# Ordering the first retention score write on VectorE against the scratch memory it reuses

A Trainium2 kernel in raw Bass, reviewed for correctness before it was run.

## The reference

~~~python
import jax, jax.numpy as jnp
from jax import lax
import numpy as np
D_MODEL = 1024
BATCH = 1
SEQ = 256
DEPTH = 1
MEM_LEN = 256
EPS = 1e-5
NEG = -1e30
RET_HEADS = 4
RET_DK = 64
RET_DV = 128
RET_CHUNK = 128
MOBA_HEADS = 8
MOBA_HD = 64
MOBA_BLOCK = 256
MOBA_TOPK = 3
MOBA_QCHUNK = 32
MEM_HEADS = 4
MEM_HD = 128
N_BRANCH = 3
N_EXPERTS = 32
TOP_K = 4
D_FF = D_MODEL
SWIGLU_LIMIT = 7.0
SWIGLU_ALPHA = 1.702
MOE_BLOCK = 256
RET_Q = RET_HEADS * RET_DK
RET_V = RET_HEADS * RET_DV
MOBA_W = MOBA_HEADS * MOBA_HD
MEM_W = MEM_HEADS * MEM_HD
IN_SPLITS = (RET_Q, RET_Q, RET_V, RET_V, MOBA_W, MOBA_W, MOBA_W, MEM_W, N_BRANCH * D_MODEL)
D_IN = sum(IN_SPLITS)
SPLIT_POINTS = tuple(int(v) for v in np.cumsum(IN_SPLITS)[:-1])
kernel_name = "hybrid_retention_moba_memory_moe"
def rms_norm(x, g):
    xf = x.astype(jnp.float32)
    y = xf * lax.rsqrt(jnp.mean(xf * xf, axis=-1, keepdims=True) + EPS)
    return (y * g.astype(jnp.float32)).astype(x.dtype)
def retention(q, k, v):
    B, S, H, dk = q.shape
    dv = v.shape[-1]
    C = RET_CHUNK
    nc = S // C
    log_g = jnp.log1p(-jnp.exp2(-5.0 - jnp.arange(H, dtype=jnp.float32)))
    i = jnp.arange(C, dtype=jnp.float32)
    diff = i[:, None] - i[None, :]
    decay_in = jnp.where(diff >= 0, jnp.exp(jnp.maximum(diff, 0.0)[None] * log_g[:, None, None]), 0.0).astype(q.dtype)
    decay_k = jnp.exp((C - 1 - i)[:, None] * log_g[None, :]).astype(q.dtype)
    decay_q = jnp.exp((i + 1)[:, None] * log_g[None, :]).astype(q.dtype)
    decay_chunk = jnp.exp(C * log_g).astype(v.dtype)
    qc = q.reshape(B, nc, C, H, dk)
    kc = k.reshape(B, nc, C, H, dk)
    vc = v.reshape(B, nc, C, H, dv)
    scores = jnp.einsum("bnihd,bnjhd->bnhij", qc, kc) * decay_in
    intra = jnp.einsum("bnhij,bnjhe->bnihe", scores, vc)
    upd = jnp.einsum("bnjhd,bnjhe->nbhde", kc * decay_k[:, :, None], vc)
    def step(state, u):
        return decay_chunk[None, :, None, None] * state + u, state
    _, prev = lax.scan(step, jnp.zeros((B, H, dk, dv), v.dtype), upd)
    cross = jnp.einsum("bnihd,nbhde->bnihe", qc * decay_q[:, :, None], prev)
    return (intra + cross).reshape(B, S, H, dv)
def moba_attention(q, k, v):
    B, H, S, d = q.shape
    BS = MOBA_BLOCK
    QC = MOBA_QCHUNK
    nb = -(-S // BS)
    n_sel = min(MOBA_TOPK, nb)
    pad = ((0, 0), (0, 0), (0, nb * BS - S), (0, 0))
    kb = jnp.pad(k, pad).reshape(B, H, nb, BS, d)
    vb = jnp.pad(v, pad).reshape(B, H, nb, BS, d)
    k_mean = jnp.mean(kb.astype(jnp.float32), axis=3)
    q_blk = jnp.arange(S) // BS
    gate = jnp.einsum("bhsd,bhnd->bhsn", q.astype(jnp.float32), k_mean)
    past = jnp.arange(nb)[None, :] < q_blk[:, None]
    gate = jnp.where(past, gate, -jnp.inf)
    _, idx = lax.top_k(gate, n_sel)
    valid = idx < q_blk[:, None]
    slopes = jnp.exp2(-8.0 * (jnp.arange(H, dtype=jnp.float32) + 1.0) / H)
    scale = d ** -0.5
    nq = S // QC
    q_ch = q.reshape(B, H, nq, QC, d).transpose(2, 0, 1, 3, 4)
    idx_ch = idx.reshape(B, H, nq, QC, n_sel).transpose(2, 0, 1, 3, 4)
    valid_ch = valid.reshape(B, H, nq, QC, n_sel).transpose(2, 0, 1, 3, 4)
    starts = jnp.arange(nq, dtype=jnp.int32) * QC
    bi = jnp.arange(B)[:, None, None, None]
    hi = jnp.arange(H)[None, :, None, None]
    kpos = jnp.arange(BS)
    def chunk(args):
        qc, idc, vld, start = args
        t = start + jnp.arange(QC)
        bid = start // BS
        k_own = lax.dynamic_index_in_dim(kb, bid, axis=2, keepdims=False)
        v_own = lax.dynamic_index_in_dim(vb, bid, axis=2, keepdims=False)
        dist_own = (t[:, None] - (bid * BS + kpos)[None, :]).astype(jnp.float32)
        sc_own = jnp.einsum("bhqd,bhkd->bhqk", qc, k_own).astype(jnp.float32) * scale - slopes[:, None, None] * dist_own
        sc_own = jnp.where(dist_own >= 0, sc_own, NEG)
        k_sel = kb[bi, hi, idc]
        v_sel = vb[bi, hi, idc]
        dist_sel = (t[None, None, :, None, None] - (idc[..., None] * BS + kpos)).astype(jnp.float32)
        sc_sel = jnp.einsum("bhqd,bhqjkd->bhqjk", qc, k_sel).astype(jnp.float32) * scale - slopes[None, :, None, None, None] * dist_sel
        sc_sel = jnp.where(vld[..., None], sc_sel, NEG)
        sc = jnp.concatenate([sc_own, sc_sel.reshape(B, H, QC, n_sel * BS)], axis=-1)
        p = jax.nn.softmax(sc, axis=-1).astype(v.dtype)
        p_own = p[..., :BS]
        p_sel = p[..., BS:].reshape(B, H, QC, n_sel, BS)
        return jnp.einsum("bhqk,bhkd->bhqd", p_own, v_own) + jnp.einsum("bhqjk,bhqjkd->bhqd", p_sel, v_sel)
    out = lax.map(chunk, (q_ch, idx_ch, valid_ch, starts))
    return out.transpose(1, 0, 3, 2, 4).reshape(B, S, H * d)
def hybrid_mixer(x, mem, g_mix, w_in, b_gate, g_ret_out, g_moba_q, g_moba_k, g_mem, w_mem_kv, g_mem_q, g_mem_k, w_br_ret, w_br_moba, w_br_mem, w_out):
    B, S, D = x.shape
    h = rms_norm(x, g_mix)
    rq, rk, rv, rg, mq, mk, mv, cq, gl = jnp.split(h @ w_in, SPLIT_POINTS, axis=-1)
    o_ret = retention(rq.reshape(B, S, RET_HEADS, RET_DK), rk.reshape(B, S, RET_HEADS, RET_DK) * (RET_DK ** -0.5), rv.reshape(B, S, RET_HEADS, RET_DV))
    o_ret = (rms_norm(o_ret, g_ret_out) * jax.nn.silu(rg.reshape(B, S, RET_HEADS, RET_DV))).reshape(B, S, RET_V)
    qm = rms_norm(mq.reshape(B, S, MOBA_HEADS, MOBA_HD), g_moba_q).transpose(0, 2, 1, 3)
    km = rms_norm(mk.reshape(B, S, MOBA_HEADS, MOBA_HD), g_moba_k).transpose(0, 2, 1, 3)
    vm = mv.reshape(B, S, MOBA_HEADS, MOBA_HD).transpose(0, 2, 1, 3)
    o_moba = moba_attention(qm, km, vm)
    M = mem.shape[1]
    mk_, mv_ = jnp.split(rms_norm(mem, g_mem) @ w_mem_kv, 2, axis=-1)
    qc = rms_norm(cq.reshape(B, S, MEM_HEADS, MEM_HD), g_mem_q)
    kc = rms_norm(mk_.reshape(B, M, MEM_HEADS, MEM_HD), g_mem_k)
    vc = mv_.reshape(B, M, MEM_HEADS, MEM_HD)
    sc = jnp.einsum("bshd,bmhd->bhsm", qc, kc).astype(jnp.float32) * (MEM_HD ** -0.5)
    p = jax.nn.softmax(sc, axis=-1).astype(vc.dtype)
    o_mem = jnp.einsum("bhsm,bmhd->bshd", p, vc).reshape(B, S, MEM_W)
    gates = jax.nn.sigmoid((gl + b_gate).astype(jnp.float32)).astype(x.dtype).reshape(B, S, N_BRANCH, D)
    y = gates[:, :, 0] * (o_ret @ w_br_ret) + gates[:, :, 1] * (o_moba @ w_br_moba) + gates[:, :, 2] * (o_mem @ w_br_mem)
    return x + y @ w_out
def moe_ffn(x, g_ffn, w_router, b_router, w_mlp1, b_mlp1, w_mlp2, b_mlp2):
    B, S, D = x.shape
    N = B * S
    xt = rms_norm(x, g_ffn).reshape(N, D)
    logits = (xt @ w_router + b_router).astype(jnp.float32)
    top_v, top_e = lax.top_k(logits, TOP_K)
    wts = jax.nn.softmax(top_v, axis=-1).astype(x.dtype)
    P = N * TOP_K
    T = MOE_BLOCK
    e_flat = top_e.reshape(P)
    tok_flat = jnp.arange(P, dtype=jnp.int32) // TOP_K
    w_flat = wts.reshape(P)
    order = jnp.argsort(e_flat)
    e_sorted = e_flat[order]
    tok_sorted = tok_flat[order]
    w_sorted = w_flat[order]
    counts = jnp.bincount(e_flat, length=N_EXPERTS)
    starts = jnp.cumsum(counts) - counts
    padded = ((counts + T - 1) // T) * T
    pad_ends = jnp.cumsum(padded)
    pad_starts = pad_ends - padded
    dest = pad_starts[e_sorted] + (jnp.arange(P) - starts[e_sorted])
    NB = -(-P // T) + N_EXPERTS
    R = NB * T
    slot_tok = jnp.full((R,), N, dtype=jnp.int32).at[dest].set(tok_sorted)
    slot_w = jnp.zeros((R,), x.dtype).at[dest].set(w_sorted)
    block_e = jnp.minimum(jnp.searchsorted(pad_ends, jnp.arange(NB) * T, side="right"), N_EXPERTS - 1)
    x_pad = jnp.concatenate([xt, jnp.zeros((1, D), xt.dtype)], axis=0)
    xb = x_pad[slot_tok].reshape(NB, T, D)
    def expert_block(args):
        xblk, e = args
        hdn = xblk @ w_mlp1[e] + b_mlp1[e]
        x_glu = jnp.minimum(hdn[:, ::2], SWIGLU_LIMIT)
        x_lin = jnp.clip(hdn[:, 1::2], -SWIGLU_LIMIT, SWIGLU_LIMIT)
        act = x_glu * jax.nn.sigmoid(SWIGLU_ALPHA * x_glu) * (x_lin + 1.0)
        return act @ w_mlp2[e] + b_mlp2[e]
    yb = lax.map(expert_block, (xb, block_e)).reshape(R, D) * slot_w[:, None]
    y = jnp.zeros((N + 1, D), x.dtype).at[slot_tok].add(yb)[:N]
    return x + y.reshape(B, S, D)
def setup_inputs(seed: int = 0) -> dict:
    key = jax.random.key(seed)
    ks = jax.random.split(key, 24)
    f32 = jnp.float32
    def nrm(k, shape, fan_in):
        return jax.random.normal(k, shape, f32) * (fan_in ** -0.5)
    def gain(k, shape):
        return 1.0 + 0.02 * jax.random.normal(k, shape, f32)
    L = DEPTH
    return {
        "x": jax.random.normal(ks[0], (BATCH, SEQ, D_MODEL), f32),
        "mem": jax.random.normal(ks[1], (BATCH, MEM_LEN, D_MODEL), f32),
        "g_mix": gain(ks[2], (L, D_MODEL)),
        "w_in": nrm(ks[3], (L, D_MODEL, D_IN), D_MODEL),
        "b_gate": 0.01 * jax.random.normal(ks[4], (L, N_BRANCH * D_MODEL), f32),
        "g_ret_out": gain(ks[5], (L, RET_DV)),
        "g_moba_q": gain(ks[6], (L, MOBA_HD)),
        "g_moba_k": gain(ks[7], (L, MOBA_HD)),
        "g_mem": gain(ks[8], (L, D_MODEL)),
        "w_mem_kv": nrm(ks[9], (L, D_MODEL, 2 * MEM_W), D_MODEL),
        "g_mem_q": gain(ks[10], (L, MEM_HD)),
        "g_mem_k": gain(ks[11], (L, MEM_HD)),
        "w_br_ret": nrm(ks[12], (L, RET_V, D_MODEL), RET_V),
        "w_br_moba": nrm(ks[13], (L, MOBA_W, D_MODEL), MOBA_W),
        "w_br_mem": nrm(ks[14], (L, MEM_W, D_MODEL), MEM_W),
        "w_out": nrm(ks[15], (L, D_MODEL, D_MODEL), D_MODEL),
        "g_ffn": gain(ks[16], (L, D_MODEL)),
        "w_router": nrm(ks[17], (L, D_MODEL, N_EXPERTS), D_MODEL),
        "b_router": 0.01 * jax.random.normal(ks[18], (L, N_EXPERTS), f32),
        "w_mlp1": nrm(ks[19], (L, N_EXPERTS, D_MODEL, 2 * D_FF), D_MODEL),
        "b_mlp1": 0.01 * jax.random.normal(ks[20], (L, N_EXPERTS, 2 * D_FF), f32),
        "w_mlp2": nrm(ks[21], (L, N_EXPERTS, D_FF, D_MODEL), D_FF),
        "b_mlp2": 0.01 * jax.random.normal(ks[22], (L, N_EXPERTS, D_MODEL), f32),
    }
def reference(x, mem, g_mix, w_in, b_gate, g_ret_out, g_moba_q, g_moba_k, g_mem, w_mem_kv, g_mem_q, g_mem_k, w_br_ret, w_br_moba, w_br_mem, w_out, g_ffn, w_router, b_router, w_mlp1, b_mlp1, w_mlp2, b_mlp2):
    for l in range(DEPTH):
        x = hybrid_mixer(x, mem, g_mix[l], w_in[l], b_gate[l], g_ret_out[l], g_moba_q[l], g_moba_k[l], g_mem[l], w_mem_kv[l], g_mem_q[l], g_mem_k[l], w_br_ret[l], w_br_moba[l], w_br_mem[l], w_out[l])
        x = moe_ffn(x, g_ffn[l], w_router[l], b_router[l], w_mlp1[l], b_mlp1[l], w_mlp2[l], b_mlp2[l])
    return x
_drawn_inputs = setup_inputs
def setup_inputs(seed=0):
    import zlib
    import numpy as np
    out = dict(_drawn_inputs(seed))
    spreads = {}
    factors = {'b_gate': 3.87,
     'g_moba_q': 11.473,
     'g_moba_k': 2.851,
     'g_mem': 4.56,
     'g_mem_q': 2.995,
     'g_mem_k': 2.812,
     'b_mlp1': 21.599,
     'b_mlp2': 24.789,
     'g_ret_out': 5.028,
     'b_router': 3.814,
     'g_ffn': 2.829}
    for name, (base, spread) in spreads.items():
        noise = np.random.default_rng([zlib.crc32(name.encode()), seed]).standard_normal(out[name].shape)
        drawn = base * np.exp(spread * noise) if base else spread * noise
        out[name] = __import__('jax').numpy.asarray(drawn.astype(out[name].dtype))
    for name, factor in factors.items():
        out[name] = (out[name] * factor).astype(out[name].dtype)
    return out
~~~

## The kernel before

This version failed with a data race:

~~~text
RaceCondition: Single-core race (core 0)
WRITE(PTs) without proper synchronization with prior op READ(PTs) which is DVE instruction #24, but this WRITE is only synchronized with DVE instructions through #21.
Prior Instruction I-1558 : DVE TensorTensor wait:S[hTh_done]>=2 out=[dt.float32r@mTl_set:[[2048, 128], [1, 2048]]] in=[dt.float32@PTs_set:[[2048, 128], [1, 2048]], dt.float32@mTh_set:[[2048, 128], [1, 2048]]] op=AluOpType.subtract  update:S[hTl_done]++1
Current Instruction I-1565 : DVE TensorTensor wait:S[table_in]>=32 out=[dt.float32@PTs_set:[[2048, 128], [1, 384]]] in=[dt.float32@PS_set+2048:[[4096, 128], [1, 384]], dt.float32@gates_set+4608:[[6144, 128], [1, 384]]] op=AluOpType.mult  update:S[bank_read0]++1
~~~

Parts that the change does not touch are left out, as marked.

~~~python
import concourse.bass as bass
from concourse import mybir
from contextlib import ExitStack
F32 = mybir.dt.float32
F32R = mybir.dt.float32r
I32 = mybir.dt.int32
U32 = mybir.dt.uint32
ALU = mybir.AluOpType
ACT = mybir.ActivationFunctionType
AX = mybir.AxisListType
P = 128
S = 256
TT = S // P
D = 1024
KC = D // P
EPS = 1e-5
RET_H, RET_DK, RET_DV = 4, 64, 128
MOBA_H, MOBA_HD = 8, 64
MEM_H, MEM_HD = 4, 128
NE = 32
TOPK = 4
FF2 = 2 * D
LIMIT, ALPHA = 7.0, 1.702
SL = 64
MISC = 4 * P + 128
MAX_ITEMS = NE + (S * TOPK) // SL
G_COLS = 512
GROUPS = [("rqk", KC), ("mq", KC), ("mk", KC), ("cq", KC), ("ck", KC), ("cv", KC), ("rv", KC), ("mv", KC), ("rg", KC)]
GROUPS += [(f"gate{i}", KC) for i in range(6)]
BRANCH_ORDER = [(n, br) for n in range(2) for br in ("moba", "ret", "mem")]
GROUPS += [(f"br_{br}{n}", 4) for n, br in BRANCH_ORDER]
GROUPS += [(f"out{n}", KC) for n in range(2)]
GI = {name: i for i, (name, _) in enumerate(GROUPS)}
W_IN_COL = {"rqk": 0, "rv": 512, "rg": 1024, "mq": 1536, "mk": 2048, "mv": 2560, "cq": 3072,
            **{f"gate{i}": 3584 + 512 * i for i in range(6)}}
UNITS = [(g, hk) for g, (_, kc) in enumerate(GROUPS) for hk in range(kc // 4)]
N_MIX = len(UNITS)
UNITS_DONE = [sum(1 for (gg, _) in UNITS if gg <= g) for g in range(len(GROUPS))]
MIX_RING = 4
NATIVE_GROUPS = ("rqk",)
SPLIT_UNITS = [m for m, (g, _) in enumerate(UNITS) if GROUPS[g][0] not in NATIVE_GROUPS]
MIX_HL = 2
SPLIT_3 = SPLIT_UNITS.index(UNITS_DONE[GI["gate5"]])
HI_SLOT = [k % MIX_HL if k < SPLIT_3 else (k - SPLIT_3 + MIX_HL) % (MIX_HL + 1) for k in range(len(SPLIT_UNITS))]
HI_LAST = [max([i for i in range(k) if HI_SLOT[i] == HI_SLOT[k]], default=None) for k in range(len(SPLIT_UNITS))]
assert N_MIX % MIX_RING == 0 and HI_SLOT[SPLIT_3 - 1] == MIX_HL - 1
W1U, W2U = 8, 4
IU = W1U + W2U
LOOPED = NE - 2
LOADS = [("up", 0, u) for u in range(W1U)]
for _j in range(1, LOOPED + 1):
    LOADS += [("up", _j, u) for u in range(W1U)] + [("down", _j - 1, v) for v in range(W2U)]
SLOTS_N = 17
LAST_BANK = {(0, 0): 4, (0, 1): 3, (1, 0): 7, (1, 1): 5}
SLOT = {load: n % SLOTS_N for n, load in enumerate(LOADS)}
USE = {load: n // SLOTS_N for n, load in enumerate(LOADS)}
LAST_DOWN = [(len(LOADS) + v) % SLOTS_N for v in range(W2U)]
assert not set(LAST_DOWN) & {SLOT[load] for load in LOADS[-IU:]}
Q_GROUPS = ["rqk", "mq", "mk", "cq", "ck"]
HEADS = [("moba", h) for h in range(MOBA_H)] + [("mem", h) for h in range(MEM_H)]
NH = len(HEADS)
SLOTS = ["mv", "rg"] + [f"gate{i}" for i in range(6)]
# ... lines 63 to 110 left out
LATE = [("cnt",), ("off",), ("tabT",), ("tab",)] + [("b2", t, n) for t in range(TT) for n in range(2)]
END = IU
LATE_PE = {(0, 2): [("tab",)], (0, END): LATE[4:6], (1, 0): [LATE[6]], (1, 1): [LATE[7]]}
LATE_DVE = {(0, 0): [("tab",)], (0, END): LATE[4:6], (1, 0): LATE[6:8]}
NORMS = ["x", "mem", "mq", "mk", "cq", "ck", "ret0", "ret1", "x2"]
SQUARES = [2, 2, 1, 1, 1, 1, 1, 1, 4]
SUMS = [0, 0, 1, 1, 1, 1, 1, 1, 1]
ROUTE = ["lg0", "lg1", "max0", "max1", "mi0", "mi1", "nv", "if", "oh0", "oh1", "m0", "m1", "posm", "rse", "w4", "ow0", "ow1",
         "g0", "g1", "g3", "n", "off", "offr", "s1", "s2", "s3", "t1", "t2", "u1", "u2", "u3", "si", "sz",
         "posi", "gi", "bsel", "it"]
PARTS = [s[1:] for s in schedule() if s[0] == "task" and (s[1] in ("oT", "yT"))]
RI = {n: i + 1 for i, n in enumerate(ROUTE)}
STEPS = schedule()
TASKS = {s[1:]: n for n, s in enumerate([s for s in STEPS if s[0] == "task"])}
N_TASKS = len(TASKS)
# ... lines 126 to 153 left out
def build(nc, a, out):
    ctx = ExitStack()
    with ctx:
        def sem(name):
            return ctx.enter_context(nc.semaphore(name))
        def sb(name, shape, dt=F32, scope=ctx):
            return scope.enter_context(nc.sbuf_tensor(name, shape, dt))
# ... lines 161 to 168 left out
        X = sb("X", [P, TT, D])
# ... lines 170 to 208 left out
        MG = sb("MG", [P, TT, NE])
# ... lines 210 to 212 left out
        PG = sb("PG", [P, 2, TT, MAX_ITEMS])
# ... lines 214 to 224 left out
        V = {g: sb(f"V_{g}", [P, TT, 512], scope=mix) for g in ("rv", "cv", "mv", "rg")}
# ... lines 226 to 228 left out
        PT = [PTs[:, i * 512:(i + 1) * 512] for i in range(4)]
# ... lines 230 to 251 left out
        XG = sb("XG", [P, KC, SL])
        AT = sb("AT", [P, KC, SL])
        Y = sb("Y", [P, 512])
        R = sb("R", [P, 512])
# ... lines 256 to 258 left out
        SG = sb("SG", [P, TT, SL])
        SS = sb("SS", [P, TT, 2 * SL])
        ST = sb("ST", [P, S])
        BL = sb("BL", [P, 4, SL], F32R)
        ends = sb("b2_and_alibi", [P, 2048 + 1536 - 128 - 3 * 256])
        SS2 = ends[:, 0:256].rearrange("p (t s) -> p t s", t=TT)
        STL = ends[:, 256:768]
# ... lines 266 to 272 left out
        PS = ctx.enter_context(nc.psum_tensor("PS", [P, 4096], F32))
# ... lines 274 to 304 left out
        wh_done, wl_done = sem("wh_done"), sem("wl_done")
        hTh_done, hTl_done = sem("hTh_done"), sem("hTl_done")
        part_high = sem("part_high")
        bias_in = [sem(f"bias_in{i}") for i in range(2)]
# ... lines 309 to 325 left out
        N_CONST, N_TABLE, N_BCAST = 1, 2, 3
# ... lines 327 to 626 left out
                if step == ("group", "br_moba0"):
                    act.wait_ge(task_done, TASKS[("pv", NH - 1)] + 1)
                    for half in range(2):
                        act.dma_start(b1raw[32 * half:32 * half + 32, :], a["b_mlp1"][0]).then_inc(b1_in, 16)
                if step == ("group", "br_mem1"):
                    load_table(ACT.Sqrt, 1)
                    act.wait_ge(b1_in, 32)
                    act.activation(b1s[0:64, :], b1raw, ACT.Copy).then_inc(b1h, 1)
                for n, t in {("half", "out0"): [(0, 0), (0, 1)], ("group", "out1"): [(1, 0)], ("half", "out1"): [(1, 1)]}.get(step, []):
                    act.wait_ge(x2_done, TT * n + t + 1)
                    act.wait_ge(sq_done, sum(SQUARES[:-1]) + TT * n + t)
                    act.activation(y[:, t, 512 * n:512 * n + 512], X[:, t, 512 * n:512 * n + 512], ACT.Square,
                                   accum_out=stat[:, 1, 8 + TT * n + t:9 + TT * n + t]).then_inc(sq_done, 1)
            def gathered_rows(i):
                act.wait_ge(ga_pe, i + 1)
                act.activation(R[:, :], banks[3], ACT.Copy).then_inc(rows_act, 1)
            def output_rows(i):
                act.wait_ge(down_used, W2U * (i + 1))
                act.activation(Y[:, :], banks[2], ACT.Copy).then_inc(yc, 1)
            def scatter_matrix(i):
                act.wait_ge(st_pe, i + 1)
                act.activation(ST[:, :], banks[6][:, 0:S], ACT.Copy).then_inc(st_act, 1)
            def activations(j):
                act.wait_ge(tr_pe, j + 1)
                act.activation(AT[:, :, :].rearrange("p (h c) s -> p h c s", h=2),
                               banks[5].rearrange("p (c h s) -> p h c s", h=2, s=SL), ACT.Copy).then_inc(at, 1)
            def body(j):
                later = not isinstance(j, int) or j >= 1
                act.wait_ge(swi, 4 * j + 1)
                act.activation(sig, glu, ACT.Sigmoid, scale=ALPHA).then_inc(sgm, 1)
                gathered_rows(j + 1)
                if later:
                    output_rows(j - 1)
                    scatter_matrix(j - 1)
                activations(j)
            gathered_rows(0)
            body(0)
            body(1)
            n_items = number_of_items(act)
            with act.Fori(2, n_items - 1) as j:
                body(j)
            j = n_items - 1
            act.wait_ge(swi, 4 * j + 1)
            act.activation(sig, glu, ACT.Sigmoid, scale=ALPHA).then_inc(sgm, 1)
            act.wait_ge(st_pe, j)
            act.activation(STL, banks[6], ACT.Copy).then_inc(st_act, 1)
            act.wait_ge(tr_pe, j + 1)
            act.activation(AT2.rearrange("p (h c) s -> p h c s", h=2),
                           banks[1].rearrange("p (c h s) -> p h c s", h=2, s=SL), ACT.Copy).then_inc(at, 1)
            output_rows(j - 1)
            act.wait_ge(down_used, W2U * (j + 1))
            act.activation(Y2, banks[0], ACT.Copy).then_inc(yc, 1)
            for t in range(TT):
                act.wait_ge(sc_pe, 4 * (j - 1) + 2 * t + 1)
                act.activation(X[:, t, 0:512], banks[LAST_BANK[t, 0]], ACT.Copy).then_inc(end_act, 1)
                act.wait_ge(end_act, t + 1)
                act.dma_start(out[0, t * P:(t + 1) * P, 0:512], X[:, t, 0:512]).then_inc(out_dma, 16)
        @block.vector
        def _(dve):
            def linked(ins, s, value):
                ins.then_inc(s, 1)
                dve.wait_ge(s, value)
            def reciprocal_roots(name, count):
                i = NORMS.index(name)
                dve.wait_ge(sd_done, i + 1)
                linked(dve.reciprocal(stat[:, 2, 16 * i:16 * i + count], stat[:, 1, 16 * i:16 * i + count]), rs_done, i + 1)
                return stat[:, 2, 16 * i:16 * i + count]
            def row_roots(name):
                i = NORMS.index(name)
                reciprocal_roots(name, TT)
                sd = stat[:, 1, 16 * i:16 * i + TT]
                dve.scalar_tensor_tensor(eps2[:, TT * i:TT * (i + 1)], sd, EPS, sd, ALU.mult, ALU.mult).then_inc(eps2_done, 1)
            def with_gain(src, k0, k1, c):
                dve.tensor_tensor(hTf[:, k0:k1, :], src[:, k0:k1, :],
                                  gcol[:, c + k0:c + k1].rearrange("p (c o) -> p c o", o=1).to_broadcast([P, k1 - k0, S]),
                                  ALU.mult).then_inc(hTf_done, 1)
            def gather_matrix(i):
                for t in range(TT):
                    dve.tensor_scalar(SG[:, t, :], slotn[:, 0:SL], posi[:, t, bass.ds(i, 1)], None, ALU.is_equal).then_inc(sg_done, 1)
                dve.tensor_scalar(BL[0:64, 0:4:3, :], ones[0:64, 0:2 * SL].rearrange("p (a s) -> p a s", a=2), bsel[:, bass.ds(i, 1)],
                                  None, ALU.mult).then_inc(sg_done, 1)
            def mix_low(m):
                k = SPLIT_UNITS.index(m)
                dve.wait_ge(wh_done, k + 1)
                dve.tensor_tensor(rest[m % MIX_RING][:, :], raw[m % MIX_RING][:, :], mix_high_part(m)[:, :].bitcast(F32), ALU.subtract)\
                    .then_inc(wl_done, 1)
            dve.memset(spare[:, :], 1.0).then_inc(warm, 1)
            dve.memset(warm_tile, 0.0).then_inc(warm, 1)
            dve.wait_ge(gains_in, 16)
            for kk in range(2):
                dve.wait_ge(xT_in[kk], 16)
                with_gain(xT, 4 * kk, 4 * kk + 4, 0)
            dve.wait_ge(hTh_done, 1)
            dve.tensor_tensor(hTl[:, :, :], hTf, hTh[:, :, :].bitcast(F32), ALU.subtract).then_inc(hTl_done, 1)
            dve.wait_ge(const_in, 16 * N_CONST)
            for step in STEPS:
                if step[0] == "split":
                    mix_low(step[1])
                    continue
                if step[0] in ("group", "half"):
                    g = step[1]
                    P2 = pair[GI[g] % 2]
                    free = pair_sem(g)
                    rx = stat[:, 2, 0:TT]
                    if g == "rqk":
                        row_roots("x")
                        dve.wait_ge(unit_used, UNITS_DONE[GI[g]])
                        for t in range(TT):
                            ins = dve.tensor_scalar(tq[0][:, t, :], P2[:, t, :], rx[:, t:t + 1], None, ALU.mult)
                        ins.then_inc(free, 1)
                        dve.wait_ge(hTl_done, 1)
                        dve.wait_ge(memT_in, 16)
                        with_gain(memT, 0, KC, KC)
                    if g == "mq":
                        row_roots("mem")
                    if g == "mk":
                        dve.wait_ge(hTh_done, 2)
                        dve.tensor_tensor(mTl[:, :, :], hTf, mTh[:, :, :].bitcast(F32), ALU.subtract).then_inc(hTl_done, 1)
                    elif g in ("mq", "mk", "cq", "ck"):
                        i, hd = NORMS.index(g), (MOBA_HD if g[0] == "m" else MEM_HD)
                        heads = 512 // hd
                        dve.wait_ge(sq_done, sum(SQUARES[:i + 1]))
                        dve.tensor_reduce(stat[:, 0, 16 * i:16 * i + TT * heads], sq.rearrange("p (g d) -> p g d", d=hd),
                                          AX.X, ALU.add).then_inc(ss_done, 1)
                        r = reciprocal_roots(g, TT * heads)
                        q = Q_GROUPS.index(g)
                        if q >= 2:
                            dve.wait_ge(task_done, TASKS[("qT", Q_GROUPS[q - 2], 1)] + 1)
                        dve.tensor_tensor(tq[q % 2][:, :, :].rearrange("p t (h d) -> p (t h) d", d=hd),
                                          P2.rearrange("p t (h d) -> p (t h) d", d=hd),
                                          r.rearrange("p (g o) -> p g o", o=1).to_broadcast([P, TT * heads, hd]),
                                          ALU.mult).then_inc(free, 1)
                    elif g.startswith("gate"):
                        i = int(g[-1])
                        dve.wait_ge(bias_in[i % 2], 16 * (i // 2 + 1))
                        dve.wait_ge(unit_used, UNITS_DONE[GI[g]])
                        for t in range(TT):
                            ins = dve.scalar_tensor_tensor(gates[:, t, 512 * i:512 * i + 512], P2[:, t, :], rx[:, t:t + 1], bg[:, i % 2, :],
                                                           ALU.mult, ALU.add)
                            if t:
                                ins.then_inc(free, 1)
                        if g == "gate4":
                            dve.wait_ge(sig_done, 1)
                            linked(dve.tensor_tensor(V["rg"][:, :, :], V["rg"][:, :, :], rgs, ALU.mult), silu_done, 1)
                            dve.tensor_tensor(o["ret"][:, :, :], o["ret"][:, :, :], V["rg"][:, :, :], ALU.mult).then_inc(silu_done, 1)
                    elif g.startswith("br_"):
                        n, br = int(g[-1]), g[3:-1]
                        gate = 2 * {"ret": 0, "moba": 1, "mem": 2}[br] + n
                        col = 512 * gate
                        half = slice(512 * n, 512 * n + 512)
                        dve.wait_ge(unit_used, UNITS_DONE[GI[g]])
                        dve.wait_ge(sig_done, gate + 2)
                        if br == BRANCH_ORDER[0][1]:
                            dve.tensor_tensor(y[:, :, half], P2, gates[:, :, col:col + 512], ALU.mult).then_inc(free, 1)
                        else:
                            linked(dve.tensor_tensor(tmp[:, :, :], P2, gates[:, :, col:col + 512], ALU.mult), free, GI[g] // 2 + 1)
                            k = 2 * n + (br == BRANCH_ORDER[-1][1]) + 1
                            if k % 2:
                                first = f"br_{BRANCH_ORDER[0][1]}{n}"
                                dve.wait_ge(pair_sem(first), GI[first] // 2 + 1)
                            linked(dve.tensor_tensor(y[:, :, half], y[:, :, half], tmp[:, :, :], ALU.add), y_done, k)
                    elif g.startswith("out"):
                        n = int(g[-1])
                        half = slice(512 * n, 512 * n + 512)
                        rows = {("half", "out0"): [0, 1], ("group", "out1"): [0], ("half", "out1"): [1]}.get(step, [])
                        for t in rows:
                            if n == 1 and t == 0:
                                dve.wait_ge(row0_done, 1)
                            else:
                                dve.wait_ge(unit_used, UNITS_DONE[GI[g]])
                            dve.tensor_tensor(X[:, t, half], X[:, t, half], P2[:, t, :], ALU.add).then_inc(x2_done, 1)
                        if step == ("half", "out0"):
                            dve.wait_ge(b1h, 1)
                            dve.tensor_tensor(b1s[32:64, :], b1raw[32:64, :], b1s[32:64, :].bitcast(F32), ALU.subtract)\
                                .then_inc(b1l, 1)
                    continue
                key = step[1:]
                kind, b = key[0], bank(key)
                done = read_sem(key)
                blocks = b.rearrange("p (c s) -> p c s", s=P)
                if kind == "qT":
                    g, t = key[1:]
                    dst = qTs[g][:, :, t * P:(t + 1) * P]
                    dve.wait_ge(task_done, TASKS[key] + 1)
                    if g == "rqk":
                        dve.tensor_copy(dst, blocks).then_inc(done, 1)
                    else:
                        c = ("mq", "mk", "cq", "ck").index(g)
                        scale = {"mq": MOBA_HD ** -0.5, "cq": MEM_HD ** -0.5}.get(g, 1.0)
                        dve.tensor_scalar(dst, blocks, qgain[:, c:c + 1], scale, ALU.mult, ALU.mult).then_inc(done, 1)
                elif kind == "ret_s":
                    h = key[1]
                    dve.wait_ge(task_done, TASKS[key] + 1)
                    if h == 0:
                        dve.wait_ge(table_in, 16 * N_TABLE)
                    if h >= 2:
                        dve.wait_ge(task_done, TASKS[("ret_o", h // 2 - 1)] + 1)
                    dve.tensor_tensor(retS[h % 2], b[:, 0:384], decay[:, 384 * h:384 * h + 384], ALU.mult).then_inc(done, 1)
                elif kind == "ret_o":
                    hp = key[1]
                    i = NORMS.index(f"ret{hp}")
                    dve.wait_ge(sq_done, sum(SQUARES[:i + 1]))
                    dve.tensor_reduce(stat[:, 0, 16 * i:16 * i + 4], sq[:, 0:512].rearrange("p (g d) -> p g d", d=RET_DV),
                                      AX.X, ALU.add).then_inc(ss_done, 1)
                    r = reciprocal_roots(f"ret{hp}", 4)
                    dve.tensor_tensor(o["ret"][:, :, 256 * hp:256 * hp + 256].rearrange("p t (h d) -> p t h d", d=RET_DV),
                                      b.rearrange("p (t h d) -> p t h d", t=TT, d=RET_DV),
                                      r.rearrange("p (t h o) -> p t h o", t=TT, o=1).to_broadcast([P, TT, 2, RET_DV]),
                                      ALU.mult).then_inc(done, 1)
                elif kind == "sc":
                    h = key[1]
                    hh, moba = HEADS[h][1], HEADS[h][0] == "moba"
                    cols = slice(2 * h, 2 * h + 2)
                    dve.wait_ge(task_done, TASKS[key] + 1)
                    src = b
                    if moba:
                        if h >= 4:
                            dve.wait_ge(task_done, TASKS[("pT", h - 4)] + 1)
                        src = probs[h % 4]
                        dve.scalar_tensor_tensor(src, alibi[:, :], 2.0 ** (-8.0 * (hh + 1) / MOBA_H), b, ALU.mult, ALU.add)\
                            .then_inc(done, 1)
                        in_sbuf(dve, key)
                    linked(dve.tensor_reduce(smx[:, 0, cols], src.rearrange("p (t s) -> p t s", s=S), AX.X, ALU.max),
                           max_done, 2 * h + 1)
                    dve.tensor_scalar(smx[:, 1, cols], smx[:, 0, cols], -1.0, None, ALU.mult).then_inc(max_done, 1)
                    dve.wait_ge(exp_done, 2 * h + 2)
                    dve.reciprocal(smx[:, 3, cols], smx[:, 2, cols]).then_inc(rcp_done if moba else done, 1)
                elif kind == "pv":
                    h = key[1]
                    br, hh = HEADS[h]
                    hd = MOBA_HD if br == "moba" else MEM_HD
                    dve.wait_ge(task_done, TASKS[key] + 1)
                    if br == "moba":
                        dve.wait_ge(rcp_done, h + 1)
                    else:
                        in_sbuf(dve, ("sc", h))
                    dve.tensor_tensor(o[br][:, :, hh * hd:(hh + 1) * hd],
                                      b[:, 0:TT * hd].rearrange("p (t d) -> p t d", d=hd),
                                      smx[:, 3, 2 * h:2 * h + 2].rearrange("p (t o) -> p t o", o=1).to_broadcast([P, TT, hd]),
                                      ALU.mult).then_inc(done, 1)
                elif kind in ("oT", "yT"):
                    t = key[2]
                    dve.wait_ge(part_high, PARTS.index(key) + 1)
                    if kind == "yT":
                        n = key[1]
                        high_part, low_part = (p[:, 4 * n:4 * n + 4, t * P:(t + 1) * P] for p in (hTh, hTl))
                    else:
                        high_part, low_part = (p[:, :, t * P:(t + 1) * P] for p in oTp[key[1]])
                    if key[1] == "ret":
                        dve.scalar_tensor_tensor(low_part, blocks, qgain[:, 4:5], high_part.bitcast(F32), ALU.mult, ALU.subtract)\
                            .then_inc(done, 1)
                    else:
                        dve.tensor_tensor(low_part, blocks, high_part.bitcast(F32), ALU.subtract).then_inc(done, 1)
                elif kind == "xT":
                    t, kk = key[1:]
                    if t == 1:
                        dve.wait_ge(task_done, TASKS[key] + 1)
                        dve.tensor_tensor(mT[:, 4 * kk:4 * kk + 4, P:S], blocks,
                                          fcol[:, 4 * kk:4 * kk + 4].rearrange("p (c o) -> p c o", o=1).to_broadcast([P, 4, P]),
                                          ALU.mult).then_inc(done, 1)
                    if (t, kk) == (1, 1):
                        dve.wait_ge(sq_done, sum(SQUARES))
                        i = NORMS.index("x2")
                        dve.tensor_tensor(stat[:, 0, 16 * i:16 * i + TT], stat[:, 1, 8:8 + TT], stat[:, 1, 10:10 + TT], ALU.add)\
                            .then_inc(ss_done, 1)
                        r = reciprocal_roots("x2", TT)
                        for i in range(TT):
                            dve.scalar_tensor_tensor(hx[:, i, :], X[:, i, :], r[:, i:i + 1], gffn[:, :], ALU.mult, ALU.mult)\
                                .then_inc(xt_done, 1)
                elif kind == "pos":
                    r = stat[:, 2, 16 * NORMS.index("x2"):]
                    for t in range(TT):
                        dve.wait_ge(logits_done, t + 1)
                        dve.scalar_tensor_tensor(lg[:, t, :], pair[GI["out0"] % 2][:, t, 0:NE], r[:, t:t + 1], brt[:, :],
                                                 ALU.mult, ALU.add).then_inc(rout, 1)
                    dve.wait_ge(rout, RI["lg1"])
                    for t in range(TT):
                        dve.max(v8[:, t, :], lg[:, t, :]).then_inc(rout, 1)
                    dve.wait_ge(rout, RI["max1"])
                    for t in range(TT):
                        dve.max_index(i8[:, t, :], v8[:, t, :], lg[:, t, :]).then_inc(rout, 1)
                    dve.tensor_scalar(nv[:, :], v8[:, :, 0], -1.0, None, ALU.mult).then_inc(rout, 1)
                    dve.wait_ge(rout, RI["mi1"])
                    linked(dve.tensor_copy(i8f[:, :, :], i8[:, :, :]), rout, RI["if"])
                    for t in range(TT):
                        dve.tensor_tensor(oh[:, t, :, :], iota32.rearrange("p (o e) -> p o e", o=1).to_broadcast([P, 4, NE]),
                                          i8f[:, t, 0:4].rearrange("p (k o) -> p k o", o=1).to_broadcast([P, 4, NE]),
                                          ALU.is_equal).then_inc(rout, 1)
                    dve.wait_ge(rout, RI["oh1"])
                    for t in range(TT):
                        dve.tensor_reduce(MG[:, t, :], oh[:, t, :, :].rearrange("p k e -> p e k"), AX.X, ALU.add).then_inc(rout, 1)
                    dve.wait_ge(task_done, TASKS[key] + 1)
                    dve.scalar_tensor_tensor(posm, b[:, 0:TT * NE].rearrange("p (t e) -> p t e", t=TT), 1.0,
                                             MG[:, :, :], ALU.add, ALU.mult).then_inc(done, 1)
                    in_sbuf(dve, key)
                    dve.tensor_scalar(posm, posm, -1.0, None, ALU.add).then_inc(rout, 1)
                    dve.wait_ge(rout, RI["posm"])
                    dve.wait_ge(zeroed, 2)
                    dve.wait_ge(b2_in, 32)
                    gather_matrix(0)
                    dve.wait_ge(rexp, TT)
                    linked(dve.reciprocal(se[:, TT:2 * TT], se[:, 0:TT]), rout, RI["rse"])
                    linked(dve.tensor_tensor(e4[:, :, :], e4[:, :, :],
                                             se[:, TT:2 * TT].rearrange("p (t o) -> p t o", o=1).to_broadcast([P, TT, 4]), ALU.mult),
                           rout, RI["w4"])
                    for t in range(TT):
                        dve.tensor_tensor(ohw[:, t, :, :], oh[:, t, :, :],
                                          e4[:, t, :].rearrange("p (k o) -> p k o", o=1).to_broadcast([P, 4, NE]),
                                          ALU.mult).then_inc(rout, 1)
                    dve.wait_ge(rout, RI["ow1"])
                    for t in range(TT):
                        dve.tensor_reduce(G[:, t, :], ohw[:, t, :, :].rearrange("p k e -> p e k"), AX.X, ALU.add).then_inc(rout, 1)
            def scatter_matrix(i, matrix):
                for t in range(TT):
                    dve.tensor_scalar(matrix[:, t, :], slotn, posi[:, t, bass.ds(i, 1)], gi[:, t, bass.ds(i, 1)],
                                      ALU.is_equal, ALU.mult).then_inc(ss_mat, 1)
            def gathered(i):
                dve.wait_ge(xt_pe, i + 1)
                dve.tensor_copy(XG[:, :, :].rearrange("p (h c) s -> p h c s", h=2),
                                banks[4].rearrange("p (c h s) -> p h c s", h=2, s=SL)).then_inc(xg, 1)
            def add(i, q):
                t, n = q // 2, q % 2
                dve.wait_ge(sc_pe, 4 * i + (q + 1))
                dve.tensor_tensor(X[:, t, 512 * n:512 * n + 512], X[:, t, 512 * n:512 * n + 512], scatter_bank(t, n), ALU.add)\
                    .then_inc(sc_add, 1)
            def late_task(key):
                kind, b, done = key[0], late_bank(key), late_read[LATE.index(key) % 2]
                if kind == "cnt":
                    dve.wait_ge(late_done, LATE.index(key) + 1)
                    dve.tensor_copy(rt[:, 0:1], b[0:NE, 0:1]).then_inc(done, 1)
                    late_in_sbuf(dve, key)
                    dve.wait_ge(rout, RI["g1"])
                    linked(dve.tensor_scalar(rt[:, 1:4], thresholds[0:NE, :], rt[:, 0:1], None, ALU.is_lt), rout, RI["g3"])
                    linked(dve.tensor_reduce(rt[:, 4:5], rt[:, 1:4], AX.X, ALU.add), rout, RI["n"])
                elif kind == "tabT":
                    dve.wait_ge(late_done, LATE.index(key) + 1)
                    dve.tensor_copy(tabT[:, :, :], b[0:NE, :].rearrange("p (a s) -> p a s", a=2)).then_inc(done, 1)
                elif kind == "off":
                    dve.wait_ge(late_done, LATE.index(key) + 1)
                    linked(dve.tensor_copy(rt[:, 5:6], b[0:NE, 0:1]), rout, RI["off"])
                    dve.tensor_copy(items[0:1, MAX_ITEMS:MAX_ITEMS + 1], b[0:1, 2:3]).then_inc(done, 1)
                    linked(dve.tensor_scalar(rt[:, 6:9], iota32[0:NE, 0:3], rt[:, 5:6], None, ALU.add), rout, RI["offr"])
                    sel = [rt[:, 16 + 16 * r:32 + 16 * r] for r in range(3)]
                    for r in range(3):
                        dve.tensor_scalar(sel[r], iota32[0:NE, 0:16], rt[:, 6 + r:7 + r], rt[:, 1 + r:2 + r], ALU.is_equal, ALU.mult)\
                            .then_inc(rout, 1)
                    dve.wait_ge(rout, RI["s3"])
                    linked(dve.tensor_tensor(selw[:, 0, NE:], sel[0], sel[1], ALU.add), rout, RI["t1"])
                    linked(dve.tensor_tensor(selw[:, 0, NE:], selw[:, 0, NE:], sel[2], ALU.add), rout, RI["t2"])
                    linked(dve.scalar_tensor_tensor(selw[:, 1, NE:], sel[1], 2.0, sel[0], ALU.mult, ALU.add), rout, RI["u1"])
                    linked(dve.scalar_tensor_tensor(selw[:, 1, NE:], sel[2], 3.0, selw[:, 1, NE:], ALU.mult, ALU.add), rout, RI["u2"])
                    dve.tensor_scalar(selw[:, 1, NE:], selw[:, 1, NE:], -float(SL), None, ALU.mult).then_inc(rout, 1)
                    dve.tensor_copy(selw[:, 0, 0:NE], ident[0:NE, 0:NE]).then_inc(rout, 1)
                    dve.memset(selw[:, 1, 0:NE], 0.0).then_inc(rout, 1)
                elif kind == "tab":
                    dve.wait_ge(late_done, LATE.index(key) + 1)
                    m = MAX_ITEMS - NE
                    dve.tensor_copy(posi[:, :, NE:], b[:, 0:2 * m].rearrange("p (t j) -> p t j", t=TT)).then_inc(rout, 1)
                    dve.tensor_copy(gi[:, :, NE:], b[:, 2 * m:4 * m].rearrange("p (t j) -> p t j", t=TT)).then_inc(rout, 1)
                    dve.tensor_copy(bsel[:, NE:], b[0:64, 4 * m:5 * m]).then_inc(rout, 1)
                    dve.tensor_copy(items[0:1, 0:NE], iota32[0:1, :]).then_inc(rout, 1)
                    dve.tensor_copy(items[0:1, NE:MAX_ITEMS], b[0:1, 5 * m:6 * m]).then_inc(done, 1)
                elif kind == "b2":
                    t, n = key[1:]
                    dve.wait_ge(late_done, LATE.index(key) + 1)
                    dve.tensor_tensor(X[:, t, 512 * n:512 * n + 512], X[:, t, 512 * n:512 * n + 512], b, ALU.add).then_inc(done, 1)
            def body(j):
                looped = not isinstance(j, int)
                if looped:
                    for q in range(4):
                        add(j - 2, q)
                else:
                    for key in LATE_DVE.get((j, 0), []):
                        late_task(key)
                dve.wait_ge(up_used, W1U * j + 1)
                if looped or j >= 1:
                    scatter_matrix(j - 1, SS)
                gather_matrix(j + 1)
                gated_unit(j)
                for key in [] if looped else LATE_DVE.get((j, END), []):
                    late_task(key)
                gathered(j + 1)
            def gated_unit(j):
                dve.wait_ge(up_used, W1U * (j + 1))
                dve.tensor_scalar(glu, PS[:, 0:1024:2], LIMIT, None, ALU.min).then_inc(swi, 1)
                dve.tensor_scalar(lin, PS[:, 1:1024:2], LIMIT, -LIMIT, ALU.min, ALU.max).then_inc(swi, 1)
                dve.wait_ge(swi, 4 * j + 2)
                dve.scalar_tensor_tensor(lin, lin, 1.0, glu, ALU.add, ALU.mult).then_inc(swi, 1)
                dve.wait_ge(swi, 4 * j + 3)
                dve.wait_ge(sgm, j + 1)
                dve.tensor_tensor(act_t, lin, sig, ALU.mult).then_inc(swi, 1)
# ... lines 1018 to 1038 left out
        def _(pe):
# ... lines 1040 to 1046 left out
            for step in STEPS:
                if step[0] == "split":
                    continue
                if step[0] in ("group", "half"):
                    g = step[1]
                    gi_, kc = GI[g], dict(GROUPS)[g]
                    if g == "mq":
                        pe.wait_ge(hTl_done, 1)
                    if g == "ck":
                        pe.wait_ge(hTl_done, 2)
                    if g.startswith("br_"):
                        for t in range(TT):
# ... lines 1059 to 1370 left out
NAMES = ["x", "mem", "g_mix", "w_in", "b_gate", "g_ret_out", "g_moba_q", "g_moba_k", "g_mem", "w_mem_kv", "g_mem_q", "g_mem_k",
         "w_br_ret", "w_br_moba", "w_br_mem", "w_out", "g_ffn", "w_router", "b_router", "w_mlp1", "b_mlp1", "w_mlp2", "b_mlp2"]
def kernel(x, mem, g_mix, w_in, b_gate, g_ret_out, g_moba_q, g_moba_k, g_mem, w_mem_kv, g_mem_q, g_mem_k, w_br_ret, w_br_moba,
# ... lines 1374 to 1381 left out
    cols += [np.tile(arrays[n][0], P // arrays[n].shape[1])[:, None] for n in ("g_moba_q", "g_moba_k", "g_mem_q", "g_mem_k", "g_ret_out")]
# ... lines 1383 to 1389 left out
    aps = {n: nc.dram_tensor(f"in_{n}", v.shape, mybir.dt.from_np(v.dtype), kind="ExternalInput").ap() for n, v in arrays.items()}
    out = nc.dram_tensor("out", (1, S, D), F32, kind="ExternalOutput").ap()
# ... lines 1392 to 1395 left out
~~~

## The change

The retention score buffers share the `PTs` memory with `hTf`, the gained transposed activations, and the low part of the memory input is still computed from `hTf` in the `mk` step. The change makes VectorE wait for `hTl_done` to reach 2 before the first retention head writes its decayed scores there. Both low-part subtractions are then complete before any score overwrites their source, and later heads inherit the order from the queue.

~~~diff
--- before.py
+++ after.py
@@ -818,8 +818,9 @@
                     h = key[1]
                     dve.wait_ge(task_done, TASKS[key] + 1)
                     if h == 0:
                         dve.wait_ge(table_in, 16 * N_TABLE)
+                        dve.wait_ge(hTl_done, 2)
                     if h >= 2:
                         dve.wait_ge(task_done, TASKS[("ret_o", h // 2 - 1)] + 1)
                     dve.tensor_tensor(retS[h % 2], b[:, 0:384], decay[:, 384 * h:384 * h + 384], ALU.mult).then_inc(done, 1)
                 elif kind == "ret_o":
~~~

## The check

The check is the build for the chip, then a run in the instruction-level simulator with its race detector on. The run must end, and the outputs must be finite and agree with the reference within bounds. The ways it can end:

A. it passes
B. a data race: two accesses to the same memory (SBUF, PSUM or DRAM) that nothing orders, a PSUM bank conflict among them
C. a semaphore race: a wait that different increments can meet, or an increment or clear that is not ordered with a wait and can change what the wait sees
D. deadlock or hang: instructions wait on each other for ever, whether the build finds the cycle, the simulator stops, or the run times out
E. NaN or inf turns up in an output or on the way
F. wrong values: finite, but they differ from the reference by more than the check allows
G. a read of memory that was never written or still holds another tile's data, or an access out of bounds
H. the build refuses the kernel: no space, an operand or instruction that the hardware rules do not allow, or a check of the builder such as low-precision accumulation
I. the chip stops the program with an error

## The review, before the run

**The reported race.** `hTf` lies in `PTs`. The prior read is `dve.tensor_tensor(mTl[:, :, :], hTf, mTh...)`, and the write is `retS[0]` in `ret_s`. `hTl_done` has two increments: `hTl` before the step loop, and `mTl` in the `mk` step. The new `dve.wait_ge(hTl_done, 2)` can be met only after `mTl` completes. The report gives I-1558 for `mTl` and I-1565 for the score write, so the producer precedes the wait in the queue. The wait cannot block itself.

- `retS[1]` and later heads follow that wait in the same queue: safe.
- ScalarE's read of `hTf` for `mTh` is covered, because `mTl` waits `hTh_done` at 2.
- `decay` is covered by `table_in`, and the PSUM operand by `task_done`.
- PE's `hTl_done` waits (1 at `mq`, 2 at `ck`) match the increments.
- Shapes and dtypes are untouched by the change.

**Least trusted place: the branch around `mTl`.** The VectorE code reads `if g == "mk":` (wait, then `mTl`), followed by `elif g in ("mq", "mk", "cq", "ck"):`. For `g == "mk"` the first arm is taken, so the `elif` body never runs. That body holds all of the `mk` normalisation:
- the `tensor_reduce` that increments `ss_done`;
- `reciprocal_roots`, which increments `rs_done`;
- the write of `tq[q % 2]`, which increments `free`.

No other VectorE code shown supplies these for `mk`.

**The race report supports this reading.** The score write was ordered only through DVE #21, while `mTl` is #24. Had the `mk` normalisation run after `mTl`, its `linked(dve.reciprocal(...), rs_done, i + 1)` would have made VectorE wait on an instruction later than #24. The order would then have gone past #24.

**Counts.**
- `SUMS` gives one sum each to `mq` and `mk`. After both, `ss_done` should be 2 but is 1. The `mk` square root on ScalarE should wait for 2.
- `cq` cannot repair this. Even if its sum released the `mk` root, `reciprocal_roots("cq")` waits `sd_done` at 5. The `cq` root then needs an `ss_done` of 3, which could come only from `ck`, later in VectorE's queue.
- `GI` is rqk 0, mq 1, mk 2, cq 3, ck 4, and `pair[GI[g] % 2]` puts rqk, mk and ck on one pair. Its semaphore gets 1 from rqk and nothing from mk. PE's transpose of `mk` and its refill of that pair for `ck` should both need 2. The next increment would be from `ck` itself, which needs that refill.
- `ck` has q = 4 and waits `TASKS[("qT", "mk", 1)] + 1`, so it also depends on the stuck transpose.

The ScalarE and PE waits are in omitted lines. The bookkeeping in `SUMS`, `NORMS` and `GI[g] // 2 + 1` fixes their values closely enough. The old run stopped at the race before these waits could matter. With the race closed, the run should go on until all three engines stand on counts that never arrive.

**Other outcomes.** If the omitted waits were looser than the tables imply, `tq[0]` would still hold rqk data for the `mk` transpose, giving wrong keys. Another overlap in `PTs` could be flagged before the stall, but the `retS` reuse shown is guarded by `task_done`. The change adds no new operand form for the build to refuse.

A 3%, B 5%, C 1%, D 86%, E 1%, F 2%, G 1%, H 1%, I 0%.

Forecast: D

## The result

The version deadlocked.

~~~text
DeadlockException: Deadlock detected!
simulate(): machine quiescent with 17 timeline(s) still parked — deadlock:
  core 0 I-1055: parked on SemWait { wait: SyncWait { sync_type: semaphore, id: 138, ant_name: Some("pair_free1"), wait_mode: sem_ge_imm, wait_value: Some(5), wait_reg: None }, receive_overhead_ns: 8 }
  core 0 I-1129: parked on SemWait { wait: SyncWait { sync_type: semaphore, id: 146, ant_name: Some("ss_done"), wait_mode: sem_ge_imm, wait_value: Some(2), wait_reg: None }, receive_overhead_ns: 4 }
  core 0 I-1570: parked on SemWait { wait: SyncWait { sync_type: semaphore, id: 161, ant_name: Some("wh_done"), wait_mode: sem_ge_imm, wait_value: Some(7), wait_reg: None }, receive_overhead_ns: 7 }
  core 0 I-1572: parked on DeviceAcquire { device: Engine { engine: DVE, component: WAIT_STAGE }, role: OTHER, parts: DeviceParts { mask: 65535, mode: 0 } }
  core 0 I-1574: parked on DeviceAcquire { device: Engine { engine: DVE, component: WAIT_STAGE }, role: OTHER, parts: DeviceParts { mask: 65535, mode: 0 } }
  core 0 I-1576: parked on DeviceAcquire { device: Engine { engine: DVE, component: WAIT_STAGE }, role: OTHER, parts: DeviceParts { mask: 65535, mode: 0 } }
  core 0 I-1578: parked on DeviceAcquire { device: Engine { engine: DVE, component: WAIT_STAGE }, role: OTHER, parts: DeviceParts { mask: 65535, mode: 0 } }
  core 0 I-2449: parked on DeviceAcquire { device: Engine { engine: PE, component: WAIT_STAGE }, role: OTHER, parts: DeviceParts { mask: 65535, mode: 0 } }
  core 0 I-2449: parked on SemWait { wait: SyncWait { sync_type: semaphore, id: 137, ant_name: Some("pair_free0"), wait_mode: sem_ge_imm, wait_value: Some(2), wait_reg: None }, receive_overhead_ns: 29 }
  core 0 I-2450: parked on DeviceAcquire { device: Engine { engine: PE, component: WAIT_STAGE }, role: OTHER, parts: DeviceParts { mask: 65535, mode: 0 } }
  core 0 I-2451: parked on DeviceAcquire { device: Engine { engine: PE, component: WAIT_STAGE }, role: OTHER, parts: DeviceParts { mask: 65535, mode: 0 } }
  core 0 I-2452: parked on DeviceAcquire { device: Engine { engine: PE, component: WAIT_STAGE }, role: OTHER, parts: DeviceParts { mask: 65535, mode: 0 } }
  core 0 I-2454: parked on DeviceAcquire { device: Engine { engine: PE, component: WAIT_STAGE }, role: OTHER, parts: DeviceParts { mask: 65535, mode: 0 } }
  core 0 I-80: parked on SemWait { wait: SyncWait { sync_type: semaphore, id: 135, ant_name: Some("unit_used"), wait_mode: sem_ge_imm, wait_value: Some(9), wait_reg: None }, receive_overhead_ns: 0 }
  Core 0: ACT waits for DVE, DVE waits for ACT.
[cut]
~~~

## The repair

A later version passed the same check. Against the failing version:

~~~diff
--- before.py
+++ after.py
@@ -736,19 +736,19 @@
                         ins.then_inc(free, 1)
                         dve.wait_ge(hTl_done, 1)
                         dve.wait_ge(memT_in, 16)
                         with_gain(memT, 0, KC, KC)
                     if g == "mq":
                         row_roots("mem")
                     if g == "mk":
                         dve.wait_ge(hTh_done, 2)
                         dve.tensor_tensor(mTl[:, :, :], hTf, mTh[:, :, :].bitcast(F32), ALU.subtract).then_inc(hTl_done, 1)
-                    elif g in ("mq", "mk", "cq", "ck"):
+                    if g in ("mq", "mk", "cq", "ck"):
                         i, hd = NORMS.index(g), (MOBA_HD if g[0] == "m" else MEM_HD)
                         heads = 512 // hd
                         dve.wait_ge(sq_done, sum(SQUARES[:i + 1]))
                         dve.tensor_reduce(stat[:, 0, 16 * i:16 * i + TT * heads], sq.rearrange("p (g d) -> p g d", d=hd),
                                           AX.X, ALU.add).then_inc(ss_done, 1)
                         r = reciprocal_roots(g, TT * heads)
                         q = Q_GROUPS.index(g)
                         if q >= 2:
                             dve.wait_ge(task_done, TASKS[("qT", Q_GROUPS[q - 2], 1)] + 1)
~~~

## Why

**The fault.** VectorE's code for the `mk` step holds two arms joined by `elif`:

`if g == "mk":` followed by the `mTl` subtraction, then `elif g in ("mq", "mk", "cq", "ck"):`.

Python takes the first arm for `mk`, so the second arm emits nothing for it. Three increments are missing: `ss_done` from the `tensor_reduce`, `rs_done` from the reciprocal, and `free` from the `tensor_tensor`. The write of the normalised keys into `tq[0]` is missing too.

**The counts.**
- `SUMS` is 0 for `x` and `mem` and 1 for `mq` and `mk`. `ss_done` therefore stands at 1 after `mq`, and should be 2 after `mk`. I-1129 is parked on `ss_done` at 2.
- `GI` gives rqk 0 and mk 2, the first two users of pair 0. Its semaphore gets 1 from rqk and should get 2 from `mk`. I-2449 on PE is parked on `pair_free0` at 2.

**The cycle.** I-1570 waits for `wh_done` at 7. In `mix_low` that is k = 6. `SPLIT_UNITS` leaves out rqk's units 0 and 1, so k = 6 is unit 8, the first half of `ck`. VectorE is therefore in `mix_low(8)`.

The next emitted `ss_done` increment in VectorE's code is the sum of `cq`. VectorE's queue is in order and `ss_done` is still below 2, so that sum lies after I-1570. On ScalarE, whose root code is not shown, the wait for `ss_done` would then come first and the seventh `wh_done` increment later.

With that order fixed, ScalarE waits for a sum behind I-1570, and VectorE waits for a high part behind I-1129. The tool says the same: "ACT waits for DVE, DVE waits for ACT." The sum meant to release ScalarE was never emitted at all.

**Followers.** PE's wait on `pair_free0` has the same missing body as its cause. I-80 fits a load into the four-slot ring that waits for unit 8 to be used. `pair_free1` at 5 is the count after gate0, the fifth user of pair 1. These two look downstream.

**The added wait.** `dve.wait_ge(hTl_done, 2)` is not the cause. Both of its increments are emitted, and no printed line is parked on `hTl_done`. The score write was I-1565 before the change, so by numbering it lies ahead of I-1570. By closing the race, the change let the run go on to a stall that was already in the code.

**The repair.** Its one changed line turns `elif` into `if`. `mk` then runs the subtraction and also the normalisation. `ss_done` reaches 2, pair 0's semaphore reaches 2, and `tq[0]` holds the keys. This cures the fault, because the missing work is emitted; no wait is loosened. The repaired version passed, and nothing else in it differs.

**Not settled.** ScalarE's root code, its writer of `wh_done` and PE's waits are in omitted lines. That I-1129 is ScalarE's `mk` root is inferred from the value 2 and the tool's last line. The parked list is also cut. Whether the repaired branch alone would have ordered the first score write, through the `rs_done` wait that follows the `mTl` subtraction, so that the added wait is now redundant, is not run.

## On a chip

The fault would hang a chip as well: the semaphore counts never arrive whatever the timing, and the run would end in an execution timeout. This rests on the code, and on the Trainium skill's "Debugging Trainium Hangs" page, which names an unsatisfiable set of semaphore waits as a cause of kernel hangs.

## The review in hindsight

The forecast was right, and the cause it named is the one the repair removes. The deciding step was to read past the edited lines: "For `g == "mk"` the first arm is taken, so the `elif` body never runs." The counts then followed, with `ss_done` at 1 where 2 is needed and pair 0's semaphore short of 2. Both awaited counts of 2 appear in the tool's message.

Using the earlier race report as evidence was also sound. Order only through #21, with `mTl` at #24, fits a VectorE queue that has no linked wait between `mTl` and the score write.

One place was not named. The review argued that even the sum of `cq` could not repair the count, because of the `sd_done` wait at 5 in `reciprocal_roots("cq")`; that argument stands. The run stopped earlier, in `mix_low` on `wh_done` at 7, before the sum of `cq`. `mix_low` was in the printed code, with `dve.wait_ge(wh_done, k + 1)`, and the review did not list it among the waits VectorE could stand on. The conclusion did not depend on it.

## What to carry to other kernels

When a change adds a wait to close a race, go on through the code that the earlier stop kept from running: here a stall was already waiting behind the race. Where a step is handled by an `if`/`elif` chain, list for each name which arm emits its increments, and add them up against the tables that the other engines count by. If a race report shows less ordering than the code seems to give, check whether the instructions that should give it were emitted at all.
